# A change to a kernel

A Trainium2 kernel in raw Bass for eight cores. Each change is traced through the code before it is run; then its result is given, and at the end why.

## The inputs

From the reference program:

~~~python
D_MODEL = 2048
BATCH = 1
SEQ = 8192
DEPTH = 1
DEC_BATCH = 128
DEC_SEQ = 8
PAST_LEN = 8192
HEAD_DIM = 64
N_Q_HEADS = 16
N_KV_HEADS = 4
GROUP = N_Q_HEADS // N_KV_HEADS
ATTN_WIDTH = N_Q_HEADS * HEAD_DIM
KV_WIDTH = N_KV_HEADS * HEAD_DIM
WINDOW = 128
BLOCK = 128
CONV_CH = D_MODEL // 2
CONV_WIDTH = 31
D_FF = 256 * (-(-8 * D_MODEL // (3 * 256)))
ROPE_THETA = 10000.0
LN_EPS = 1e-5
ALPHA = (2 * DEPTH) ** 0.25
BETA = (8 * DEPTH) ** -0.25
ATTN_SCALE = HEAD_DIM ** -0.5
NEG = -1e30
N_IN = ATTN_WIDTH + 2 * KV_WIDTH + 2 * CONV_CH + 2 * D_MODEL
SPLITS = tuple(np.cumsum([ATTN_WIDTH, KV_WIDTH, KV_WIDTH, CONV_CH, CONV_CH, D_MODEL]).tolist())
def setup_inputs(seed: int = 0) -> dict:
    key = jax.random.key(seed)
    ks = jax.random.split(key, 26)
    nbuf = min(WINDOW, PAST_LEN)
    f32 = jnp.float32
    def nrm(k, shape, scale):
        return jax.random.normal(k, shape, f32) * scale
    return {
        "x_prompt": nrm(ks[0], (BATCH, SEQ, D_MODEL), 1.0),
        "x_sample": nrm(ks[1], (DEC_BATCH, DEC_SEQ, D_MODEL), 1.0),
        "c_prompt": nrm(ks[2], (BATCH, D_MODEL), 1.0),
        "c_sample": nrm(ks[3], (DEC_BATCH, D_MODEL), 1.0),
        "cache_k_win": nrm(ks[4], (DEPTH, DEC_BATCH, nbuf, N_KV_HEADS, HEAD_DIM), 1.0),
        "cache_v_win": nrm(ks[5], (DEPTH, DEC_BATCH, nbuf, N_KV_HEADS, HEAD_DIM), 1.0),
        "state_conv": nrm(ks[6], (DEPTH, DEC_BATCH, CONV_WIDTH - 1, CONV_CH), 0.5),
        "w_ada": nrm(ks[7], (DEPTH, D_MODEL, 6 * D_MODEL), 0.5 * D_MODEL ** -0.5),
        "b_ada": nrm(ks[8], (DEPTH, 6 * D_MODEL), 0.1),
        "w_in": nrm(ks[9], (DEPTH, D_MODEL, N_IN), D_MODEL ** -0.5),
        "attn_sinks": nrm(ks[10], (DEPTH, N_Q_HEADS), 0.5),
        "w_dw": nrm(ks[11], (DEPTH, CONV_WIDTH, CONV_CH), CONV_WIDTH ** -0.5),
        "b_dw": nrm(ks[12], (DEPTH, CONV_CH), 0.01),
        "cn_gain": 1.0 + nrm(ks[13], (DEPTH, CONV_CH), 0.01),
        "cn_bias": nrm(ks[14], (DEPTH, CONV_CH), 0.01),
        "w_br_attn": nrm(ks[15], (DEPTH, ATTN_WIDTH, D_MODEL), BETA * ATTN_WIDTH ** -0.5),
        "w_br_conv": nrm(ks[16], (DEPTH, CONV_CH, D_MODEL), BETA * CONV_CH ** -0.5),
        "w_out": nrm(ks[17], (DEPTH, D_MODEL, D_MODEL), BETA * D_MODEL ** -0.5),
        "ln1_gain": 1.0 + nrm(ks[18], (DEPTH, D_MODEL), 0.01),
        "ln1_bias": nrm(ks[19], (DEPTH, D_MODEL), 0.01),
        "w_ffn_gate": nrm(ks[20], (DEPTH, D_MODEL, D_FF), D_MODEL ** -0.5),
        "w_ffn_up": nrm(ks[21], (DEPTH, D_MODEL, D_FF), D_MODEL ** -0.5),
        "w_ffn_down": nrm(ks[22], (DEPTH, D_FF, D_MODEL), BETA * D_FF ** -0.5),
        "ln2_gain": 1.0 + nrm(ks[23], (DEPTH, D_MODEL), 0.01),
        "ln2_bias": nrm(ks[24], (DEPTH, D_MODEL), 0.01),
    }
~~~

## The kernel

This version passes the check below. Parts that the changes do not touch are left out, as marked.

~~~python
import numpy as np
from contextlib import ExitStack
import concourse.bass as bass
import concourse.mybir as mybir
from concourse.bass_utils import run_bass_kernel_spmd
F32 = mybir.dt.float32
BF16 = mybir.dt.bfloat16
AF = mybir.ActivationFunctionType
ALU = mybir.AluOpType
AX = mybir.AxisListType
D = 2048
NCORE = 8
ALPHA = 2.0 ** 0.25
EPS = 1e-5
# ... lines 15 to 21 stand in the diff
FT = [(0, 16), (16, 32), (32, 44)]
TILES = [8, 0, 1, 2, 3, 4, 5, 6, 7]
ALL = (0, 1, 2, 3, 4, 5, 6, 7)
ATT = [("s", n, 0) for n in range(4)] + [("p", b, i) for b in range(8) for i in range(4)]
NU = len(ATT)
def start_order():
    out, t = [], 0
    for k in range(16):
        out.append(("ada", k % 2, k // 2))
        while t < 10 and (t + 1) * 16 <= (k + 1) * 10:
# ... lines 32 to 49 stand in the diff
        out.append(("br", j))
        if j + 3 < 16:
            out.append(("gate", j + 3))
    return out
def ffn_units(th):
    lo, hi = FT[th]
    if th > 0:
        return [(j, c) for j in range(lo, hi) for c in range(3)]
    return [(0, 0), (0, 1), "T7", (1, 0), (1, 1), "T8", (0, 2), (1, 2)] + [(j, c) for j in range(2, hi) for c in range(3)]
# ... lines 59 to 65 stand in the diff
            out.append(("gate", j))
        elif j % 2 == 0:
            out.append(("brw", j // 2))
    out += [("wo", k) for k in range(5, 8)]
# ... lines 70 to 76 left out
class Flag:
    def __init__(self, sem, at):
        self.sem, self.at, self.n = sem, at, 0
    def up(self, ins, key=None):
        ins.then_inc(self.sem, 1)
        self.n += 1
        if key is not None:
            self.at[key] = self.n
    def note(self, key):
        self.at[key] = self.n
class Landed:
    def __init__(self, sem, at):
        self.sem, self.at, self.n = sem, at, 0
    def up(self, ins, key=None):
        ins.then_inc(self.sem, 16)
        self.n += 16
        if key is not None:
            self.at[key] = self.n
    def note(self, key):
        self.at[key] = self.n
class Lane:
    def __init__(self, e, flag, final):
        self.e, self.flag, self.final, self.seen = e, flag, final, {}
    def wait_ge(self, flag, key):
        value = flag.at[key] if self.final else flag.at.get(key, 0)
        if value > self.seen.get(id(flag), 0):
            self.seen[id(flag)] = value
            self.e.wait_ge(flag.sem, value)
# ... lines 105 to 107 left out
    def go(self, ins, key=None):
        self.flag.up(ins, key)
    def step(self, ins, key=None):
        if self.flag.n > 0:
            ins._wait_ge(self.flag.sem, self.flag.n)
        self.flag.up(ins, key)
def emit(nc, at, bank, final):
    def din(name, shape):
        return nc.dram_tensor(name, list(shape), F32, kind="ExternalInput").ap()
    def dout(name, shape):
        return nc.dram_tensor(name, list(shape), F32, kind="ExternalOutput").ap()
    def dtmp(name, shape):
        return nc.dram_tensor(name, list(shape), F32, kind="Internal").ap()
# ... lines 121 to 127 left out
    stconv = din("stconv", [16, 30, 1024])
    w1 = din("w1", [14, 128, 4096])
    wgt = din("wgt", [16, 128, 4096])
    wbr = din("wbr", [8, 128, 4096])
    wo = din("wo", [8, 128, 4096])
# ... lines 133 to 140 stand in the diff
    lngb = din("lngb", [4, D])
    ropec = din("ropec", [128, 1280])
    ropes = din("ropes", [128, 1280])
    flagd = din("flagd", [128, 1])
    identd = din("identd", [128, 128])
# ... lines 146 to 155 left out
    modD = dtmp("modD", [2, 17, D])
    x1D = dtmp("x1D", [9, 128, D])
    with ExitStack() as st:
        def flag(name):
            return Flag(st.enter_context(nc.semaphore(name)), at.setdefault(name, {}))
        def landed(name):
            return Landed(st.enter_context(nc.semaphore(name)), at.setdefault(name, {}))
        def place(name, shape, dt, off):
            return nc.alloc_sbuf_tensor_at(name, list(shape), dt, offset=off)
        pe_done, act_done, dve_done = flag("pe_done"), flag("act_done"), flag("dve_done")
        ring_in = [landed(f"ring{i}_in") for i in range(NRING)]
        wo_in = [landed(f"wo{i}_in") for i in range(5)]
        dx_in, du_in = landed("dx_in"), landed("du_in")
# ... lines 169 to 176 stand in the diff
        x1_out = [landed(f"x1_{i}_out") for i in range(3)]
        gs_in, gp_in, lng_in, g2_in, lng2_in = landed("gs_in"), landed("gp_in"), landed("lng_in"), landed("g2_in"), landed("lng2_in")
        xr_in = [landed(f"xr{t}_in") for t in range(9)]
        ps = [st.enter_context(nc.psum_tensor(f"ps{i}", [128, 512], F32)) for i in range(8)]
        M0 = 16512
        TAB = M0 + 12800
# ... lines 183 to 189 left out
        DG = RO + 10240
# ... lines 191 to 195 left out
        def small(name, shape, dt=F32):
            size = int(np.prod(shape[1:])) * (4 if dt == F32 else 2)
            t = place(name, shape, dt, cur[0])
            cur[0] += -(-size // 32) * 32
            assert cur[0] <= TAB
            return t
        identb = small("identb", [128, 128], BF16)
        onesf = small("onesf", [128, 128])
# ... lines 204 to 210 stand in the diff
        nsink = small("nsink", [128, 5, 4])
        flg = small("flg", [128, 1])
        eps_t = small("eps_t", [128, 1])
        stats = small("stats", [128, 4, 6])
        mv = small("mv", [128, 2])
        rstd0 = small("rstd0", [128, 2])
        nmr0 = small("nmr0", [128, 2])
# ... lines 218 to 225 stand in the diff
        uT = place("uT", [128, 16, 1280], BF16, UT)
        qT = place("qT", [128, 8, 1152], BF16, QO)
        gluT = place("gluT", [128, 8, 1056], BF16, GLU)
# ... lines 229 to 238 left out
        diag = place("diag", [128, 31, 128], BF16, DG)
# ... lines 240 to 242 left out
        P = [place(f"P{i}", [128, 4, 256], BF16, TM + 2048 * i) for i in range(2)]
        PT = place("PT", [128, 4, 2, 128], BF16, TM + 4096)
# ... lines 245 to 278 left out
        def pool_program(e):
            pool = Lane(e, None, final)
            def load(*key):
                n = SLOT[key]
                if n >= NRING:
                    pool.wait_ge(pe_done, ("ring", n - NRING))
# ... lines 285 to 296 left out
                elif kind == "gate":
                    src = wgt[key[1]]
                elif kind == "brw":
                    src = wbr[key[1]]
                elif kind == "wo":
                    src = wo[key[1]]
                elif kind == "gu":
                    src = w4[key[1]]
                elif kind == "dn":
                    src = w5[key[1] * 8 + key[2] * 2 + key[3]]
                else:
                    src = w5[16 + key[1]]
                ring_in[n % NRING].up(e.dma_start(out=ring[n % NRING][:], in_=src), n)
            ident_in.up(e.dma_start(out=identb[:], in_=identd), "ident")
            for key in ORDER:
# ... lines 312 to 326 left out
                if key == ("brw", 7):
                    pool.wait_ge(pe_done, ("gate", 15))
                    for k in range(3, 5):
                        wo_in[k].up(e.dma_start(out=woR[k][:], in_=wo[k]), "all")
                if key == ("gu", 36):
                    pool.wait_ge(pe_done, ("down", 1))
                    dx_in.up(e.dma_start(out=dxR[:], in_=w5[16]), "all")
            pool.wait_ge(pe_done, ("gu", 43))
            du_in.up(e.dma_start(out=duR[:], in_=w5[21]), "all")
# ... lines 336 to 342 stand in the diff
                    sp.wait_ge(xs_in[t % 2], t - 2)
                xs_in[t % 2].up(e.dma_start(out=xs[t % 2][:], in_=xin[t]), t)
                if t == 1:
                    const_in.up(e.dma_start(out=flg[:], in_=flagd))
# ... lines 347 to 359 stand in the diff
            sp.wait_ge(dve_done, "kf")
# ... lines 361 to 375 stand in the diff
            for t in range(8):
                gs_in.up(e.dma_start(out=g1s[t * 16:(t + 1) * 16, :], in_=modD[0, 1:17, :]), "all")
            lng_in.up(e.dma_start(out=gain1[:], in_=lngb[0:1, :].broadcast_to([128, D])))
            lng_in.up(e.dma_start(out=bias1[:], in_=lngb[1:2, :].broadcast_to([128, D])), "all")
            sp.wait_ge(pe_done, ("br", 15))
# ... lines 381 to 383 left out
            for p in range(9):
                sp.wait_ge(dve_done, ("x1", p))
                x1_out[p % 3].up(e.dma_start(out=x1D[TILES[p]], in_=XS[p % 3][:]), p)
                if p + 3 < 9:
                    sp.wait_ge(act_done, ("z1", p))
                    sp.wait_ge(x1_out[p % 3], p)
                    xres_in[p % 3].up(e.dma_start(out=XS[p % 3][:], in_=xin[TILES[p + 3] + 1]), p + 3)
            sp.wait_ge(act_done, ("z1", 8))
            sp.wait_ge(pe_done, ("T1", 8))
            for k in range(3):
                sp.wait_ge(x1_out[k], 6 + k)
            sp.wait_ge(pe_done, ("gu", 4))
# ... lines 396 to 398 left out
            for t in range(9):
                sp.wait_ge(pe_done, ("gu", 5 + t))
                xr_in[t].up(e.dma_start(out=XR[:, t, :], in_=x1D[t]), "all")
            sp.wait_ge(pe_done, ("gu", 20))
# ... lines 403 to 405 left out
            sp.wait_ge(du_in, "all")
            lng2_in.up(e.dma_start(out=gain2[:], in_=lngb[2:3, :].broadcast_to([128, D])))
            lng2_in.up(e.dma_start(out=bias2[:], in_=lngb[3:4, :].broadcast_to([128, D])), "all")
            for t in range(9):
                sp.wait_ge(dve_done, ("y", t))
                y_out.up(e.dma_start(out=y_main[t], in_=XR[:, t, :]), "all")
            sp.wait_ge(y_out, "all")
            sp.wait_ge(copy_out, "all")
            sp.wait_ge(kv_out, "all")
            sp.wait_ge(gf_out[0], 6)
            sp.wait_ge(gf_out[1], 7)
        def pe_program(e):
            pe = Lane(e, pe_done, final)
            cursor, holder = {}, {}
            def take(u, among=ALL):
# ... lines 421 to 423 left out
                if b in holder:
                    for reader in (act_done, dve_done):
                        if ("free", holder[b]) in reader.at:
                            pe.wait_ge(reader, ("free", holder[b]))
# ... lines 428 to 430 left out
            def slot(*key):
                n = SLOT[key]
                pe.wait_ge(ring_in[n % NRING], n)
                return ring[n % NRING]
            def release(*key):
                pe_done.note(("ring", SLOT[key]))
            def group(out, pairs, u=None):
                for i, (lhsT, rhs) in enumerate(pairs):
                    ins = e.matmul(out, lhsT=lhsT, rhs=rhs, start=(i == 0), stop=(i == len(pairs) - 1))
                if u is not None:
                    pe_done.up(ins, u)
            def ada_cols(v, b, among):
                r = slot("ada", v, b)[:].rearrange("p (k c) -> p k c", c=256)
                u = ("ada", v, b)
                p = ps[take(u, among)]
                for jj in range(2):
                    for kc in range(16):
# ... lines 448 to 459 stand in the diff
                    pv = ps[b][:].bitcast(BF16).rearrange("p (k c) -> p k c", c=128)
                    for k8 in range(8):
                        kc = half * 8 + k8
                        ins = e.transpose(out=pv[:, k8, :], in_=ztile[:, kc * 128:(kc + 1) * 128], identity=identb[:])
                    pe_done.up(ins, (*u, half))
                pe_done.note(u)
            pe.wait_ge(ident_in, "ident")
# ... lines 467 to 473 left out
            def proj(name, i, chunks, ws):
                r = slot(name, i) if i is not None else slot(name)
                rv = r[:].rearrange("p (k c) -> p k c", c=256)
                for c, (lo, hi) in enumerate(chunks):
                    for w in ws:
                        u = (name, i, c, w)
                        p = ps[take(u)]
                        for kc in range(16):
                            pe.wait_ge(dve_done, ("u", kc))
                            ins = e.matmul(p[:, 0:hi - lo], lhsT=rv[:, kc, w * 128:(w + 1) * 128], rhs=uT[:, kc, lo:hi],
# ... lines 484 to 531 left out
            def values(n):
# ... lines 533 to 535 left out
                pe.wait_ge(act_done, ("free", ("PT", n)))
                for h in range(4):
                    if kind == "p":
                        for kt in range(2):
                            ins = e.matmul(p[:, h * 64:(h + 1) * 64], lhsT=PT[:, h, kt, :], rhs=vb[:, b + kt, h * 64:(h + 1) * 64],
                                           start=(kt == 0), stop=(kt == 1))
                    else:
                        s = 4 * b + h
                        for g in range(4):
                            row = slice(32 * g, 32 * g + 32)
                            e.matmul(p[row, h * 64:(h + 1) * 64], lhsT=PT[:, h, 0, row], rhs=vcb[:, s, g * 64:(g + 1) * 64], start=True, stop=False)
                            ins = e.matmul(p[row, h * 64:(h + 1) * 64], lhsT=PT[:, h, 1, row], rhs=vb[:, 9, g * 64:(g + 1) * 64], start=False, stop=True)
                pe_done.up(ins, u)
            def turn_o(n):
                kind, b, i = ATT[n]
                u = ("OT", n)
                pv = ps[take(u, (5,))][:].bitcast(BF16)
                if kind == "p":
                    for gp in range(2):
                        ins = e.transpose(out=pv[:, gp * 128:(gp + 1) * 128], in_=Ob[:, gp * 128:(gp + 1) * 128], identity=identb[:])
                else:
                    for h in range(4):
                        for half in range(2):
                            ins = e.transpose(out=pv[half * 64:(half + 1) * 64, h * 128:(h + 1) * 128], in_=Ob[:, h * 64:(h + 1) * 64], identity=identb[:])
                pe_done.up(ins, u)
            def conv(i8, c, h):
                u = ("conv", i8, c)
                if h == 0:
                    p = ps[take(u, (6, 7))]
                else:
                    p = ps[bank[u]]
                pe.wait_ge(dve_done, ("diag", i8, h))
                npc = 384 if c < 2 else 256
                c0 = CH[c][0] - 126
                for w in range(16 * h, 31 if h else 16):
                    ins = e.matmul(p[:, 0:npc], lhsT=diag[:, w, :], rhs=gluT[:, i8, c0 + w:c0 + w + npc], start=(w == 0), stop=(w == 30),
                                   skip_group_check=True)
                    if c == 2:
# ... lines 574 to 585 stand in the diff
                    scores(n + 1)
                if n > 0:
                    pe.wait_ge(dve_done, ("free", ("O", n - 1)))
                    turn_o(n - 1)
# ... lines 590 to 597 stand in the diff
            pe.wait_ge(dve_done, ("free", ("O", NU - 1)))
            turn_o(NU - 1)
            for kind, j in gate_order():
                if kind == "gate":
# ... lines 602 to 615 left out
                else:
                    r = slot("brw", j // 2)[:].rearrange("p (j k c) -> p j k c", j=2, c=128)
                    pe.wait_ge(dve_done, ("free", ("OT", NU - 1)))
# ... lines 619 to 629 left out
            for p, t in enumerate(TILES):
                for n in range(4):
# ... lines 632 to 634 left out
                    for kc in range(16):
                        k = 2 * n + kc // 8
                        if k < 5:
                            pe.wait_ge(wo_in[k], "all")
# ... lines 639 to 647 left out
            for th in range(3):
# ... lines 649 to 664 left out
                if th < 2:
                    for n in range(4):
                        ra, rb = slot("dn", th, n, 0), slot("dn", th, n, 1)
                        for t in range(9):
                            u = ("dn", th, n, t)
                            pe.wait_ge(dve_done, ("hT", hi - 1, t // 3))
# ... lines 671 to 675 left out
                else:
                    def last(u, p, kcs, n, t):
                        for kc in kcs:
                            k = kc // 2
                            if k == 0:
                                pe.wait_ge(dx_in, "all")
                            elif k == 5:
                                pe.wait_ge(du_in, "all")
# ... lines 684 to 698 left out
        def act_program(e):
            act = Lane(e, act_done, final)
            def psum(u):
                act.wait_ge(pe_done, u)
                return ps[bank.get(u, 0)]
            act.wait_ge(const_in, "all")
            act.go(e.activation(out=csT[:].rearrange("p k c -> p (k c)"), in_=craw[:], func=AF.Silu), "silu")
            def z0(t):
# ... lines 707 to 709 left out
                if t >= 2:
                    act.wait_ge(pe_done, ("T0", t - 2))
# ... lines 712 to 738 left out
            def exps(n):
                m = n % 2
                act.wait_ge(dve_done, ("negm", n))
                for h in range(4):
                    p = ps[bank.get(("S", n, h), 0)]
                    act.go(e.activation(out=P[m][:, h, :], in_=p[:, 0:256], func=AF.Exp, bias=sx[:, m, 1, h:h + 1], scale=0.125,
                                        accum_out=sx[:, m, 3, h:h + 1]), ("free", ("S", n, h)))
# ... lines 746 to 752 stand in the diff
                    act.wait_ge(gf_out[1], 7)
                p = ps[bank.get(("conv", i8, c), 0)]
                act.go(e.activation(out=Y[:, i8, c, :], in_=p[:, 0:384], func=AF.Identity, bias=cvT[:, i8, 0:1], scale=1.0), ("free", ("conv", i8, c)))
                if k >= 2:
# ... lines 757 to 763 stand in the diff
                act.go(e.activation(out=PT[:].rearrange("p h k q -> p (h k q)"), in_=p[:].bitcast(BF16), func=AF.Copy), ("free", u))
                for i8, c in later:
                    conv(i8, c)
                later = [(a[0], a[1]) for kind, *a in PIECES[n] if kind == "conv" and a[2] == 1]
# ... lines 768 to 807 left out
            def turned1(p):
# ... lines 809 to 813 left out
                for k8 in range(8):
                    kc = 8 + k8
# ... lines 816 to 843 left out
        def dve_program(e):
            dve = Lane(e, dve_done, final)
            def psum(u):
                dve.wait_ge(pe_done, u)
# ... lines 848 to 850 left out
            dve.wait_ge(const_in, "all")
            dve.go(e.tensor_scalar(out=bT[:, 1, :], in0=bT[:, 1, :], scalar1=1.0, scalar2=None, op0=ALU.add))
            dve.go(e.tensor_scalar(out=bT[:, 3, :], in0=bT[:, 3, :], scalar1=1.0, scalar2=None, op0=ALU.add), "bT")
# ... lines 854 to 863 stand in the diff
                dve.go(e.tensor_copy(out=uT[:, 8:16, t * 128:(t + 1) * 128], in_=p[:].bitcast(BF16).rearrange("p (k c) -> p k c", c=128)), ("free", u))
            def stat(t):
                dve.wait_ge(xs_in[t % 2], t)
# ... lines 867 to 883 left out
            dve.wait_ge(act_done, ("free", ("T0", 9, 0)))
# ... lines 885 to 897 left out
                        dve.go(e.tensor_tensor(out=gluT[:, i8, lo - 96:hi - 96], in0=p[:, 0:hi - lo], in1=sgt[k % 2][:, 0:hi - lo], op=ALU.mult), ("free", u))
# ... lines 899 to 904 left out
                        dve.step(e.tensor_tensor(out=gf[i8 % 2][:], in0=p[:, 0:384], in1=sgt[k % 2][:, 0:384], op=ALU.mult), ("free", u))
# ... lines 906 to 908 left out
            dve.wait_ge(rope_in, "all")
            def rope(name, i, c, lo, hi, dst_a, dst_b, fp):
# ... lines 911 to 914 left out
                dve.go(e.tensor_tensor(out=rt[1][:, 0:n], in0=pa[:, 0:n], in1=rsin[:, lo:hi], op=ALU.mult), ("free", ua))
                pb = psum(ub)
                dve.go(e.tensor_tensor(out=rt[2][:, 0:n], in0=pb[:, 0:n], in1=rsin[:, lo:hi], op=ALU.mult))
                dve.go(e.tensor_tensor(out=rt[3][:, 0:n], in0=pb[:, 0:n], in1=rcos[:, lo:hi], op=ALU.mult), ("free", ub))
                dve.step(e.tensor_tensor(out=dst_a, in0=rt[0][:, 0:n], in1=rt[2][:, 0:n], op=ALU.subtract))
                dve.go(e.tensor_tensor(out=dst_b, in0=rt[3][:, 0:n], in1=rt[1][:, 0:n], op=ALU.add), ("rope", name, i, c))
                if fp:
                    dve.go(e.tensor_tensor(out=kf[:, 0, :], in0=rt[0][:, n - 256:n], in1=rt[2][:, n - 256:n], op=ALU.subtract))
# ... lines 923 to 931 stand in the diff
                                     in_=qT[:, :, 1024:1152].rearrange("p (i a) (t s) -> p a i t s", a=2, s=16)[:, ab, :, :, :]), "qs")
            def biggest(n):
                m = n % 2
                dve.wait_ge(pe_done, ("S", n))
# ... lines 936 to 953 left out
            def turned_o(n):
                kind, b, i = ATT[n]
                u = ("OT", n)
                pv = psum(u)[:].bitcast(BF16)
                if kind == "p":
                    dve.go(e.tensor_copy(out=qT[:, 2 * i:2 * i + 2, b * 128:(b + 1) * 128], in_=pv[:, 0:256].rearrange("p (g q) -> p g q", g=2)), ("free", u))
# ... lines 960 to 994 stand in the diff
                if n + 1 < NU:
                    biggest(n + 1)
                if n > 0:
                    turned_o(n - 1)
                for i8, c in older:
# ... lines 1000 to 1020 stand in the diff
                    recip(n + 1)
            norm(NU - 1)
            for i8, c in older + later:
                sums(i8, c)
# ... lines 1025 to 1028 left out
                dve.step(e.tensor_copy(out=cm[:, c, :], in_=pm[:, 0:384]), ("free", ("stat", c, 0)))
                dve.step(e.tensor_tensor(out=cr[:, c, :], in0=cm[:, c, :], in1=cm[:, c, :], op=ALU.mult))
                pq = psum(("stat", c, 1))
                dve.step(e.tensor_tensor(out=cr[:, c, :], in0=pq[:, 0:384], in1=cr[:, c, :], op=ALU.subtract), ("free", ("stat", c, 1)))
                dve_done.note(("cvar", c))
            for c in range(3):
                dve.wait_ge(act_done, ("croot", c))
                dve.go(e.reciprocal(out=cr[:, c, :], in_=cr[:, c, :]))
                for i8 in range(8):
# ... lines 1038 to 1043 stand in the diff
                    pa = psum(ua)
                    dve.wait_ge(act_done, ("free", ("gate", j, 1, c)))
                    dve.step(e.tensor_tensor(out=tA[:], in0=pa[:, 0:384], in1=sg[j % 3][:, 0, c * 384:(c + 1) * 384], op=ALU.mult), ("free", ua))
                    pc = psum(uc)
                    dve.go(e.tensor_tensor(out=tB[:], in0=pc[:, 0:384], in1=sg[j % 3][:, 1, c * 384:(c + 1) * 384], op=ALU.mult), ("free", uc))
# ... lines 1049 to 1053 left out
                dve.step(e.tensor_tensor(out=tW[:], in0=p[:], in1=G[:, cs], op=ALU.mult), ("free", u))
                dve.fence()
                dve.go(e.scalar_tensor_tensor(out=X[:, cs], in0=X[:, cs], scalar=first, in1=tW[:], op0=ALU.mult, op1=ALU.add, accum_out=col), key)
            def mean(pp, src, nsrc, dst, key):
                if nsrc > 1:
                    dve.step(e.tensor_reduce(out=ln[:, pp, 4:5], in_=src, axis=AX.X, op=ALU.add))
                    src = ln[:, pp, 4:5]
# ... lines 1061 to 1068 left out
            def before1(p):
                pp = p % 2
                dve.wait_ge(act_done, ("var1", p))
                dve.wait_ge(lng_in, "all")
# ... lines 1073 to 1097 left out
            for p in range(9):
                t = TILES[p]
                dve.wait_ge(gs_in if t == 8 else gp_in, "all")
# ... lines 1101 to 1113 left out
            def mult(j, c):
                k = FIDX[(j, c)]
                u = ("gu", j, c, 1)
                dve.wait_ge(act_done, ("free", ("gu", j, c, 0)))
                p = psum(u)
                jj = j % 16
                dve.go(e.tensor_tensor(out=hT[:, jj, c * 384:(c + 1) * 384], in0=p[:, 0:384], in1=(tA if k % 2 == 0 else tB)[:], op=ALU.mult), ("free", u))
                dve_done.note(("hT*", k))
                dve_done.note(("hT", j, c))
            for th in range(3):
# ... lines 1124 to 1129 left out
                if th < 2:
                    if th == 0:
                        dve.wait_ge(g2_in, "all")
                    for n in range(4):
                        cs = slice(n * 512, (n + 1) * 512)
                        for t in range(9):
                            u = ("dn", th, n, t)
                            p = psum(u)
                            if th == 0:
                                dve.wait_ge(xr_in[t], "all")
                            dve.step(e.tensor_tensor(out=tW[:], in0=p[:], in1=(g2s if t == 8 else g2p)[:, cs], op=ALU.mult), ("free", u))
# ... lines 1141 to 1145 left out
            def after(t):
                pp = t % 2
                dve.wait_ge(act_done, ("var3", t))
                dve.wait_ge(lng2_in, "all")
# ... lines 1150 to 1165 left out
    at, bank = {}, {}
# ... lines 1167 to 1184 left out
def kernel(x_prompt, x_sample, c_prompt, c_sample, cache_k_win, cache_v_win, state_conv,
# ... lines 1186 to 1197 left out
    w1 = np.stack([_tile_w(w_in0[:, cols], 256)[0] for cols in glu + [ks, np.arange(1280, 1536)] + qs])
    wgt = np.stack([_tile_w(w_in0[:, np.concatenate([3584 + np.arange(j * 128, (j + 1) * 128), 5632 + np.arange(j * 128, (j + 1) * 128)])], 256)[0]
                    for j in range(16)])
    rows = np.concatenate([((2 * gp + x) * 4 + i) * 64 + head for i in range(4) for gp in range(2) for x in range(2)])
    wba, wbc = f(w_br_attn)[0][rows], f(w_br_conv)[0]
    wbr = np.stack([_tile_units([m[:, j * 128:(j + 1) * 128] for j in (2 * p, 2 * p + 1) for m in (wba, wbc)]) for p in range(8)])
    wo = f(w_out)[0].reshape(2, 8, 128, 4, 512).transpose(3, 0, 2, 1, 4).reshape(8, 128, 4096)
    wg, wu = f(w_ffn_gate)[0], f(w_ffn_up)[0]
    w4 = np.stack([_tile_units([wg[:, j * 128:(j + 1) * 128], wu[:, j * 128:(j + 1) * 128]]) for j in range(44)])
    wd = f(w_ffn_down)[0].reshape(44, 128, D)
    w5 = np.concatenate([wd[0:32].reshape(2, 2, 8, 128, 4, 512).transpose(0, 4, 1, 3, 2, 5).reshape(16, 128, 4096),
# ... lines 1209 to 1216 stand in the diff
    sinkd = np.concatenate([sinkp, sinks], axis=1).reshape(128, 20)
    wdwd = f(w_dw)[0].reshape(31, 8, 128).transpose(2, 1, 0).reshape(128, 248)
    cvd = np.stack([f(b_dw)[0], f(cn_gain)[0], f(cn_bias)[0]]).reshape(3, 8, 128).transpose(2, 1, 0).reshape(128, 24)
    lngb = np.stack([f(ln1_gain)[0], f(ln1_bias)[0], f(ln2_gain)[0], f(ln2_bias)[0]])
    identd = np.eye(128, dtype=np.float32)
# ... lines 1222 to 1233 left out
    for c in range(NCORE):
# ... lines 1235 to 1238 left out
        pos = np.concatenate([c * 1024 - 128 + np.arange(1152), 8192 + np.arange(128) // 16])
        ang = pos.astype(np.float32)[None, :] * inv[np.arange(128) % 32][:, None]
        maskd = np.concatenate([m_prev, m_own, m_none if c == 0 else m_prev, m_own], axis=1)
        m = dict(xin=xin, cT=cvec.reshape(17, 16, 128).transpose(2, 1, 0).reshape(128, 272), kcTd=halves(ck),
# ... lines 1243 to 1249 stand in the diff
    if "nc" not in _CACHE:
        _CACHE["nc"] = build_nc()
    res = run_bass_kernel_spmd(_CACHE["nc"], in_maps, core_ids=list(range(NCORE)))
# ... lines 1253 to 1267 left out
    return tuple(np.ascontiguousarray(a).astype(np.float32) for a in out)
~~~

## The check

Each version is built for the chip and then run in the instruction-level simulator with its race detector on. The run must end, and the outputs must be finite and agree with the reference within bounds. A version can fail by a data race, a semaphore race, a deadlock, NaN or inf, wrong values, a read of memory that it has not written, or a refusal by the build. The simulator fills memory that was never written with NaN and refuses most reads of bytes that still belong to an earlier tile.

## Change 1, to the kernel above

~~~diff
--- before.py
+++ after.py
@@ -15,7 +15,6 @@
 NEG = -1e30
 RT2048 = 2048.0 ** 0.5
 NRING = 4
-NBSL = 5
 CH = [(128, 512), (512, 896), (896, 1280)]
 GCH = [(96, 512), (512, 896), (896, 1280)]
 KCH = [(0, 512), (512, 896), (896, 1280)]
@@ -32,18 +31,27 @@
             out.append(("T", t))
             t += 1
     return out
+CORD = (1, 2, 0, 3, 4, 5, 6, 7)
 def pieces():
-    late = [("ada", 2, b) for b in range(8)] + [("ada", v, b) for b in range(8) for v in (3, 4)] + [("ada", 5, b) for b in range(8)]
-    conv = [("conv", i8, c, h) for i8 in range(8) for c in range(3) for h in range(2)]
-    steps = [late[2 * n:2 * n + 2] for n in range(4)]
-    late = late[8:]
-    mixed = []
-    for k in range(24):
-        mixed += [conv[2 * k], conv[2 * k + 1], late[k]]
+    def rows(v):
+        out = []
+        for b in range(8):
+            out.append(("ada", v, b))
+            if b > 1 and b % 2 == 0:
+                out.append(("row", v, b // 2 - 1))
+        return out + [("row", v, 3)]
+    late = rows(2) + [("ada", v, b) for b in range(8) for v in (3, 4)] + rows(5)
+    conv = [("conv", i8, c, h) for i8 in CORD for c in range(3) for h in range(2)]
+    steps = [late[0:2], conv[0:2]]
+    late, conv = late[2:], conv[2:]
+    for n in (3, 3, 2, 2):
+        steps.append(conv[:n] + late[:2])
+        late, conv = late[2:], conv[n:]
+    nl, nc = len(late), len(conv)
     for n in range(32):
-        steps.append(mixed[72 * n // 32:72 * (n + 1) // 32])
+        steps.append(conv[nc * n // 32:nc * (n + 1) // 32] + late[nl * n // 32:nl * (n + 1) // 32])
     return steps
-PIECES = pieces()
+PRE_A, PRE_B, *PIECES = pieces()
 def gate_order():
     out = [("gate", 0), ("gate", 1), ("gate", 2)]
     for j in range(16):
@@ -59,7 +67,7 @@
 def ring_order():
     out = [("ada", v, b) for kind, v, b in [x for x in start_order() if x[0] == "ada"]]
     out += [("glu", i) for i in range(8)] + [("k",), ("v",)] + [("q", i) for i in range(4)]
-    for step in PIECES:
+    for step in [PRE_A, PRE_B] + PIECES:
         out += [p for p in step if p[0] == "ada"]
     for kind, j in gate_order():
         if kind == "gate":
@@ -133,8 +141,7 @@
     w4 = din("w4", [44, 128, 4096])
     w5 = din("w5", [22, 128, 4096])
     wa = din("wa", [48, 128, 4096])
-    badaT = din("badaT", [128, 64])
-    badar = din("badar", [2, D])
+    badaT = din("badaT", [128, 96])
     sinkd = din("sinkd", [128, 20])
     wdwd = din("wdwd", [128, 8 * 31])
     cvd = din("cvd", [128, 24])
@@ -169,8 +176,7 @@
         const_in, ident_in, mask_in, rope_in = landed("const_in"), landed("ident_in"), landed("mask_in"), landed("rope_in")
         state_in, cache_in = landed("state_in"), landed("cache_in")
         xs_in = [landed(f"xs{i}_in") for i in range(2)]
-        bsl_in = [landed(f"bsl{i}_in") for i in range(NBSL)]
-        row_out = [landed(f"row{i}_out") for i in range(2)]
+        row_out = landed("row_out")
         gf_out = [landed(f"gf{i}_out") for i in range(2)]
         kv_out, copy_out, y_out = landed("kv_out"), landed("copy_out"), landed("y_out")
         xres_in = [landed(f"xres{i}_in") for i in range(3)]
@@ -204,7 +210,9 @@
         csT = small("csT", [128, 16, 17], BF16)
         mod1 = small("mod1", [128, 2, 16, 17])
         mod2 = small("mod2", [128, 2, 16, 17])
-        bT = small("bT", [128, 4, 16])
+        mod3 = small("mod3", [128, 2, 16, 17])
+        bT = small("bT", [128, 6, 16])
+        identf = small("identf", [128, 128])
         wdwT = small("wdwT", [128, 8, 31])
         cvT = small("cvT", [128, 8, 3])
         sink = small("sink", [128, 5, 4])
@@ -218,8 +226,7 @@
         sx = small("sx", [128, 2, 6, 4])
         rs = small("rs", [128, 2, 4])
         ln = small("ln", [128, 2, 12])
-        rowsb = [small(f"rowsb{i}", [17, 256]) for i in range(2)]
-        bsl = [small(f"bsl{i}", [17, 256]) for i in range(2)] + [place(f"bsl{i}", [17, 256], F32, TAB + 1024 * (i - 2)) for i in range(2, NBSL)]
+        rowq = place("rowq", [17, 512], F32, TAB)
         tA = place("tA", [128, 384], F32, TAB)
         tB = place("tB", [128, 384], F32, TAB + 1536)
         tW = place("tW", [128, 512], F32, TAB)
@@ -336,7 +343,7 @@
         def sp_program(e):
             sp = Lane(e, None, final)
             const_in.up(e.dma_start(out=craw[:], in_=cT))
-            const_in.up(e.dma_start(out=bT[:], in_=badaT.rearrange("p (v c) -> p v c", v=4)))
+            const_in.up(e.dma_start(out=bT[:], in_=badaT.rearrange("p (v c) -> p v c", v=6)))
             for t in range(10):
                 if t >= 2:
                     sp.wait_ge(act_done, ("z", t - 2))
@@ -347,13 +354,9 @@
                     const_in.up(e.dma_start(out=wdwT[:], in_=wdwd.rearrange("p (i w) -> p i w", w=31)))
                     const_in.up(e.dma_start(out=cvT[:], in_=cvd.rearrange("p (i w) -> p i w", w=3)))
                     const_in.up(e.dma_start(out=sink[:], in_=sinkd.rearrange("p (i w) -> p i w", w=4)), "all")
+            rope_in.up(e.dma_start(out=identf[:], in_=identd))
             rope_in.up(e.dma_start(out=rcos[:], in_=ropec))
             rope_in.up(e.dma_start(out=rsin[:], in_=ropes), "all")
-            def bias_slice(k):
-                c0 = (k % 8) * 256
-                bsl_in[k % NBSL].up(e.dma_start(out=bsl[k % NBSL][:], in_=badar[k // 8:k // 8 + 1, c0:c0 + 256].broadcast_to([17, 256])), k)
-            for k in range(NBSL):
-                bias_slice(k)
             for i8 in range(8):
                 sp.wait_ge(dve_done, ("gf", i8))
                 gf_out[i8 % 2].up(e.dma_start(out=cnew[i8], in_=gf[i8 % 2][:, 226:384]), i8)
@@ -361,15 +364,11 @@
             kv_out.up(e.dma_start(out=knew, in_=kf[:]))
             sp.wait_ge(act_done, "vf")
             kv_out.up(e.dma_start(out=vnew, in_=vf[:]), "all")
-            for k in range(NBSL, 16 + NBSL):
-                sp.wait_ge(dve_done, ("row", k - NBSL))
-                c0 = ((k - NBSL) % 8) * 256
-                row_out[(k - NBSL) % 2].up(e.dma_start(out=modD[(k - NBSL) // 8, :, c0:c0 + 256], in_=rowsb[(k - NBSL) % 2][:]), k - NBSL)
-                if k < 16:
-                    sp.wait_ge(bsl_in[k % NBSL], k - NBSL)
-                    bias_slice(k)
-            for k in range(2):
-                sp.wait_ge(row_out[k], 14 + k)
+            for g in range(2):
+                for q in range(4):
+                    sp.wait_ge(dve_done, ("row", g, q))
+                    row_out.up(e.dma_start(out=modD[g, :, q * 512:(q + 1) * 512], in_=rowq[:]), (g, q))
+            sp.wait_ge(row_out, (1, 3))
             sp.wait_ge(act_done, ("convT", 2, 7))
             xres_in[0].up(e.dma_start(out=XS[0][:], in_=xin[9]), 0)
             sp.wait_ge(pe_done, ("gate", 15))
@@ -448,12 +447,14 @@
                         ins = e.matmul(p[:, jj * 32:jj * 32 + 17], lhsT=r[:, kc, jj * 128:(jj + 1) * 128], rhs=csT[:, kc, :], start=(kc == 0), stop=(kc == 15))
                 pe_done.up(ins, u)
                 release("ada", v, b)
-            def ada_rows(v, b, among):
-                r = slot("ada", v, b)[:].rearrange("p (k c) -> p k c", c=256)
-                u = ("ada", v, b)
+            def gate_row(v, q, among):
+                u = ("row", v, q)
                 p = ps[take(u, among)]
-                group(p[0:17, 0:256], [(csT[:, kc, :], r[:, kc, :]) for kc in range(16)], u)
-                release("ada", v, b)
+                for b in (2 * q, 2 * q + 1):
+                    pe.wait_ge(dve_done, ("free", ("ada", v, b)))
+                for k in range(4):
+                    ins = e.matmul(p[0:17, k * 128:(k + 1) * 128], lhsT=mod3[:, v // 4, 4 * q + k, :], rhs=identf[:], start=True, stop=True)
+                pe_done.up(ins, u)
             def turn(u, ztile):
                 for half in range(2):
                     b = take((*u, half))
@@ -574,12 +575,17 @@
                         ins = e.matmul(p[:, 256:384], lhsT=diag[:, w, :], rhs=gs[:, i8, w * 16:w * 16 + 128], start=False, stop=(w == 30),
                                        skip_group_check=True)
                 pe_done.up(ins, (*u, h))
+            for v, b in [a[1:] for a in PRE_A]:
+                ada_cols(v, b, (4,))
+            pe.wait_ge(rope_in, "all")
             pe.wait_ge(mask_in, "all")
             pe.wait_ge(cache_in, "all")
             pe.wait_ge(state_in, "all")
             pe.wait_ge(act_done, ("v", 9))
             pe.wait_ge(dve_done, "qs")
             scores(0)
+            for i8, c, h in [a[1:] for a in PRE_B]:
+                conv(i8, c, h)
             for n in range(NU):
                 turn_p(n)
                 if n + 1 < NU:
@@ -590,8 +596,8 @@
                 for kind, *a in PIECES[n]:
                     if kind == "conv":
                         conv(*a)
-                    elif a[0] in (2, 5):
-                        ada_rows(*a, (4,))
+                    elif kind == "row":
+                        gate_row(*a, (4,))
                     else:
                         ada_cols(*a, (4,))
                 values(n)
@@ -746,7 +752,7 @@
                 act_done.note(("exp", n))
                 act.go(e.activation(out=sx[:, m, 4, :], in_=sx[:, m, 2, :], func=AF.Exp), ("esk", n))
             def conv(i8, c):
-                k = 3 * i8 + c
+                k = 3 * CORD.index(i8) + c
                 act.wait_ge(pe_done, ("conv", i8, c, 1))
                 if k == 0:
                     act.wait_ge(gf_out[0], 6)
@@ -757,7 +763,7 @@
                     act.wait_ge(dve_done, ("sum", k - 2))
                 act.step(e.activation(out=sq[k % 2][:], in_=Y[:, i8, c, :], func=AF.Square), ("sq", k))
             exps(0)
-            later = []
+            later = [(a[0], a[1]) for kind, *a in PRE_B if a[2] == 1]
             for n in range(NU):
                 u = ("PT", n)
                 p = psum(u)
@@ -854,10 +860,10 @@
             dve.go(e.tensor_scalar(out=nsink[:], in0=sink[:], scalar1=-1.0, scalar2=None, op0=ALU.mult))
             def ada_cols(v, b):
                 u = ("ada", v, b)
-                dst, src = (mod1, v) if v < 2 else (mod2, v - 3)
+                dst, src, row = {0: (mod1, 0, 0), 1: (mod1, 1, 1), 2: (mod3, 0, 4), 3: (mod2, 0, 2), 4: (mod2, 1, 3), 5: (mod3, 1, 5)}[v]
                 p = psum(u)
                 dve.go(e.tensor_tensor(out=dst[:, src, 2 * b:2 * b + 2, :], in0=p[:, 0:64].rearrange("p (j c) -> p j c", j=2)[:, :, 0:17],
-                                       in1=bT[:, 2 * (v > 1) + src, 2 * b:2 * b + 2].unsqueeze(2).to_broadcast([128, 2, 17]), op=ALU.add), ("free", u))
+                                       in1=bT[:, row, 2 * b:2 * b + 2].unsqueeze(2).to_broadcast([128, 2, 17]), op=ALU.add), ("free", u))
             def turned0(t):
                 u = ("T0", t, 1)
                 p = psum(u)
@@ -923,9 +929,21 @@
                     dve.go(e.tensor_tensor(out=kf[:, 1, :], in0=rt[3][:, n - 256:n], in1=rt[1][:, n - 256:n], op=ALU.add), "kf")
             for c, (lo, hi) in enumerate(KCH):
                 rope("k", None, c, lo, hi, kT[:, 0, lo:hi], kT[:, 1, lo:hi], c == 2)
+            def diagonal(i8, h):
+                lo, hi = (0, 16) if h == 0 else (16, 31)
+                at = CORD.index(i8)
+                if at > 0:
+                    dve.wait_ge(pe_done, ("conv", CORD[at - 1], 2, h))
+                dve.go(e.tensor_tensor(out=diag[:, lo:hi, :], in0=identb[:].unsqueeze(1).to_broadcast([128, hi - lo, 128]),
+                                       in1=wdwT[:, i8, lo:hi].unsqueeze(2).to_broadcast([128, hi - lo, 128]), op=ALU.mult), ("diag", i8, h))
             for i in range(4):
                 for c, (lo, hi) in enumerate(CH):
                     rope("q", i, c, lo, hi, qT[:, 2 * i, lo - 128:hi - 128], qT[:, 2 * i + 1, lo - 128:hi - 128], False)
+                if i == 1:
+                    dve.wait_ge(ident_in, "ident")
+                    dve.wait_ge(kv_out, "all")
+                if 1 <= i < 3:
+                    diagonal(CORD[0], i - 1)
             dve.fence()
             for ab in range(2):
                 dve.go(e.tensor_copy(out=qs[:, ab, :, :].rearrange("p s (i t) -> p i t s", i=4),
@@ -960,35 +978,25 @@
                 else:
                     dst = qT[:, :, 1024:1152].rearrange("p (i g) (t s) -> p g i t s", g=2, s=16)
                     src = pv[:, 0:512].rearrange("p (h g x i t) -> p h g x i t", h=4, g=2, x=2, i=4)
-                    for h in range(4):
-                        for x in range(2):
-                            half = slice(64 * x, 64 * x + 64)
-                            for g in range(2):
-                                dve.go(e.tensor_copy(out=dst[half, g, :, :, 4 * b + h], in_=src[half, h, g, x, :, :]), ("free", u))
+                    for x in range(2):
+                        half = slice(64 * x, 64 * x + 64)
+                        for g in range(2):
+                            dve.go(e.tensor_copy(out=dst[half, g, :, :, 4 * b:4 * b + 4].rearrange("p i t h -> p h i t"), in_=src[half, :, g, x, :, :]), ("free", u))
             def sums(i8, c):
-                k = 3 * i8 + c
+                k = 3 * CORD.index(i8) + c
                 dve.wait_ge(act_done, ("sq", k))
-                if i8 == 0:
+                if k < 3:
                     dve.step(e.tensor_copy(out=ysum[:, c, :], in_=Y[:, i8, c, :]))
                     dve.go(e.tensor_copy(out=ysq[:, c, :], in_=sq[k % 2][:]), ("sum", k))
                 else:
                     dve.step(e.tensor_tensor(out=ysum[:, c, :], in0=ysum[:, c, :], in1=Y[:, i8, c, :], op=ALU.add))
                     dve.go(e.tensor_tensor(out=ysq[:, c, :], in0=ysq[:, c, :], in1=sq[k % 2][:], op=ALU.add), ("sum", k))
-            def diagonal(i8, h):
-                lo, hi = (0, 16) if h == 0 else (16, 31)
-                if i8 > 0:
-                    dve.wait_ge(pe_done, ("conv", i8 - 1, 2, h))
-                dve.go(e.tensor_tensor(out=diag[:, lo:hi, :], in0=identb[:].unsqueeze(1).to_broadcast([128, hi - lo, 128]),
-                                       in1=wdwT[:, i8, lo:hi].unsqueeze(2).to_broadcast([128, hi - lo, 128]), op=ALU.mult), ("diag", i8, h))
             dve.wait_ge(mask_in, "all")
-            dve.wait_ge(ident_in, "ident")
+            for v, b in [a[1:] for a in PRE_A]:
+                ada_cols(v, b)
             biggest(0)
             recip(0)
-            dve.wait_ge(kv_out, "all")
-            diagonal(0, 0)
-            diagonal(0, 1)
-            older, later = [], []
-            rows = 0
+            older, later = [], [(a[0], a[1]) for kind, *a in PRE_B if a[2] == 1]
             for n in range(NU):
                 if n > 0:
                     norm(n - 1)
@@ -1000,21 +1008,20 @@
                     sums(i8, c)
                 older, later = later, []
                 for kind, *a in PIECES[n]:
-                    if kind == "ada" and a[0] in (2, 5):
-                        u = ("ada", *a)
-                        dve.wait_ge(bsl_in[rows % NBSL], rows)
-                        if rows >= 2:
-                            dve.wait_ge(row_out[rows % 2], rows - 2)
+                    if kind == "row":
+                        u = ("row", *a)
+                        g, q = a[0] // 4, a[1]
+                        if g + q > 0:
+                            dve.wait_ge(row_out, (g, q - 1) if q > 0 else (0, 3))
                         p = psum(u)
-                        dve.go(e.tensor_tensor(out=rowsb[rows % 2][:], in0=p[0:17, 0:256], in1=bsl[rows % NBSL][:], op=ALU.add), ("free", u))
-                        dve_done.note(("row", rows))
-                        rows += 1
+                        dve.go(e.tensor_copy(out=rowq[:], in_=p[0:17, :]), ("free", u))
+                        dve_done.note(("row", g, q))
                     elif kind == "ada":
                         ada_cols(*a)
                     elif kind == "conv":
                         i8, c, h = a
-                        if c == 2 and i8 < 7:
-                            diagonal(i8 + 1, h)
+                        if c == 2 and i8 != CORD[-1]:
+                            diagonal(CORD[CORD.index(i8) + 1], h)
                         if h == 1:
                             later.append((i8, c))
                 if n + 1 < NU:
@@ -1038,6 +1045,7 @@
                     dve.step(e.tensor_tensor(out=Y[:, i8, c, :], in0=Y[:, i8, c, :], in1=cm[:, c, :], op=ALU.subtract))
                     dve.step(e.tensor_tensor(out=Y[:, i8, c, :], in0=Y[:, i8, c, :], in1=cr[:, c, :], op=ALU.mult), ("cnorm", c, i8))
             dve.wait_ge(act_done, ("convT", 2, 7))
+            dve.wait_ge(row_out, (1, 3))
             for j in range(16):
                 for c in range(3):
                     ua, uc = ("br", j, c, 0), ("br", j, c, 1)
@@ -1209,8 +1217,7 @@
                          wd[32:44].reshape(6, 2, 128, D).transpose(0, 2, 1, 3).reshape(6, 128, 4096)])
     wa = _tile_w(f(w_ada)[0], 256)
     ba = f(b_ada)[0].reshape(6, D)
-    badaT = ba[[0, 1, 3, 4]].reshape(4, 16, 128).transpose(2, 0, 1).reshape(128, 64)
-    badar = ba[[2, 5]]
+    badaT = ba[[0, 1, 3, 4, 2, 5]].reshape(6, 16, 128).transpose(2, 0, 1).reshape(128, 96)
     sk = f(attn_sinks)[0].reshape(4, 4)
     sinkp = np.broadcast_to(sk.T[None], (128, 4, 4))
     sinks = np.broadcast_to(np.repeat(sk.reshape(16), 8)[:, None, None], (128, 1, 4))
@@ -1243,7 +1250,7 @@
                  vcd=cv.reshape(16, 128, 256).transpose(1, 0, 2).reshape(128, -1),
                  stTd=stc.reshape(16, 30, 8, 128).transpose(3, 2, 1, 0).reshape(128, 8, 480),
                  cachek=ck.reshape(16, 128, 256), cachev=cv.reshape(16, 128, 256), stconv=stc,
-                 w1=w1, wgt=wgt, wbr=wbr, wo=wo, w4=w4, w5=w5, wa=wa, badaT=badaT, badar=badar, sinkd=sinkd, wdwd=wdwd, cvd=cvd, lngb=lngb,
+                 w1=w1, wgt=wgt, wbr=wbr, wo=wo, w4=w4, w5=w5, wa=wa, badaT=badaT, sinkd=sinkd, wdwd=wdwd, cvd=cvd, lngb=lngb,
                  ropec=np.cos(ang), ropes=np.sin(ang), flagd=np.full((128, 1), 0.0 if c == 0 else 1.0), identd=identd,
                  maskd=maskd, mscd=mscd, msnd=msnd)
         in_maps.append({k: np.ascontiguousarray(v, dtype=np.float32) for k, v in m.items()})
~~~

### Trace

1. The hunks, in order.
   - `NBSL` is removed. `CORD`, a new `pieces()`, and `PRE_A, PRE_B, *PIECES` are added. `ring_order` walks the two pre-steps.
   - `badaT` grows to [128, 96] and `badar` goes. `bsl_in` and the two-entry `row_out` become one `row_out`.
   - `mod3` and `identf` are added and `bT` grows to 6 rows. `rowsb`/`bsl` become `rowq` at TAB.
   - SP: `identf` load on `rope_in`; bias slices removed; eight row stores.
   - PE: `ada_rows` becomes `gate_row` (bank 4); `PRE_A` and `PRE_B` are issued around `scores(0)`.
   - ACT: `k` follows `CORD`; `later` is seeded.
   - DVE: `ada_cols` takes six v's; `diagonal` moves into the q loop; `turned_o` merges copies; `sums` and rows change; a `row_out` wait precedes the br loop.
   - Host: `badaT` is reordered and `badar` is dropped.

2. Does the schedule have 36 entries? `rows(2)` gives 8 ada and 4 row, the v=3,4 part 16, `rows(5)` 12, so `late` is 40; `conv` is 48. The steps are PRE_A, PRE_B, four, then 32, 38 in all, leaving 36 = NU. The four take 10 convs and 8 late items, leaving 36 and 30. The final slices end at `nc` and `nl`, so nothing is lost. `nc` is local here. Order in `rows`: ada 0,1,2,row0,3,4,row1,5,6,row2,7,row3; each row follows its two ada pieces.

3. Ring order: the ada keys go in as PRE_A, then PIECES, which is the order in which PE calls `slot` and `release`. The v sequence is unchanged, 32 keys. Pool lines 312 to 326 are left out; no printed line ties a load to the removed names.

4. Space: the smalls in bytes before the change are 256+512+544+2176+2176+256+992+96+96+96+32+32+96+32+32+32+192+32+96 = 7776, plus 4096 for two `rowsb` and two `bsl`, total 11872. After: 7776+2176 (`mod3`)+128 (`bT`)+512 (`identf`) = 10592. This shrinks, so `assert cur[0] <= TAB` still holds.

5. Is `mod3` right? Host order `[0, 1, 3, 4, 2, 5]` puts v=2 at row 4 and v=5 at row 5; the map uses `2: (mod3, 0, 4)` and `5: (mod3, 1, 5)`. v=3,4 stay on rows 2,3, and the add of 1.0 stays on rows 1 and 3, the scales. `gate_row` reads `mod3[:, v // 4, 4 * q + k, :]`: v=2 gives 0, v=5 gives 1. Chunk 4q+k was written by ada b = 2q or 2q+1, and PE waits for `("free", ("ada", v, b))` of both.

6. `gate_row` operands: lhsT [128,17] fp32, rhs `identf` [128,128] fp32, out [17,128] in a 512-column bank. Four matmuls with `start=True` share one bank. The Trainium skill's PSUM page says `first_mm` clears bits, not data; nothing accumulates afterwards, so all 512 columns survive. `identf` is loaded fp32 to fp32 from SP, no cast, and PE runs `pe.wait_ge(rope_in, "all")` (48) before any row. DVE reads `p[0:17, :]`, fully written.

7. Row store: row (0,0) has no wait; (0,1) waits (0,0); (1,0) waits (0,3); (1,3) waits (1,2). SP issues each DMA after `("row", g, q)`. One DMA at a time uses `row_out`, values 16 to 128, so no foreign increments can fill a wait; the skill's DMA page asks for the full 16 and that is what is waited for. Columns `q*512` match chunks 4q..4q+3. SP waits (1,3) before reading `modD`.

8. `rowq` at TAB overlays `tA`, `tB` and `tW`. Can `tA` overwrite it while the last DMA reads? `dve.wait_ge(row_out, (1, 3))` precedes the br loop. The old `bsl` 2 to 4 occupied TAB to TAB+3072 through the same phase, and `rowq` needs 2048 of that. Other placements there are left out.

9. Early diagonals: q loop i=1 waits `ident_in` and `kv_out`, builds `diagonal(1, 0)`; i=2 builds `diagonal(1, 1)`. Deadlock? `kv_out` needs the gf stores, `kf` (k ropes, earlier on DVE) and `vf` from ACT after the v projection, which PE issues before q. No cycle. Could `diag` cover rope scratch still used by q ropes 2 and 3? DG is RO+10240, the size of two 5120-byte rope tables if they start at RO. The placements of `rt` and the tables are left out, so this is unproved, but nothing printed shows an overlap.

10. First PE trips: PRE_A ada (2,0),(2,1) on bank 4; the second take waits for DVE's free of the first, done before `biggest(0)` and after `qs`, which needs only q. DVE issues in that same order. `scores(0)` follows and then conv (1,0) halves, whose diagonals are made in the q loop. State, cache and mask waits all stay ahead of PRE_B.

11. Conv pipeline. k0 = (1,0) goes in PRE_B; PIECES[0] has (1,1,0),(1,1,1),(1,2,0); PIECES[1] has (1,2,1),(2,0,0),(2,0,1); PIECES[2] has both halves of (2,1); PIECES[3] both of (2,2).
    - Banks alternate over 6 and 7. In PIECES[0] (1,2,0) needs k0 freed: ACT does it at n=0 after PT(0), and `turn_p(0)` precedes the pieces.
    - In PIECES[1] k3 needs k1 freed: ACT n=1 after PT(1). Good.
    - `diagonal(2, 0)` comes from DVE step 0 and `diagonal(2, 1)` from step 1's first piece, after PE's (1,2,1). PE's (2,0,1) waits for it, while DVE before that piece needs only `biggest(2)`, `turned_o(0)` and `sums` of k0, all issued earlier by PE and ACT.

12. ACT's `("sum", k - 2)`: at n=2 ACT runs k2 and k3. k3 wants sum 1, which DVE makes in step 2 from `older`, before `recip(3)`. DVE needs scores(3), issued after `turn_p(2)`, whose `exps(2)` is printed as earlier work than PT(2). No cycle. At n=3 k4 wants sum 2, in DVE step 3. Later steps carry one or two halves and are slacker.

13. Seeds agree: ACT `later` runs (1,0) at n=0; DVE moves it to `older` at n=0 and sums it at n=1. k<3 is CORD[0], so `ysum`/`ysq` start with a copy. The last index is still i8=7, k=23.

14. Same step, ada then row: PE row waits for DVE's ada free; both engines take convs first, then late items in one order. Closed. The local `at` in `diagonal` shadows the dictionary only inside that function.

15. `turned_o`: `dst[half, g, :, :, 4b:4b+4]` as p h i t is 64×4×4×8, and `src[half, :, g, x]` has the same shape with partitions matched; three free dims. It reads bf16 from PSUM and writes SBUF, which the skill's PSUM page permits. Four copies cover the old sixteen.

16. Earlier writes: `Y[:, 1]` and most of `Y[:, 2]`, `sq` and `ysum` are now written in the sample steps, where there were no convs. ACT still waits for both `gf_out` at k=0, and `Y[:, 0]` comes only after PIECES[4], past the sample values. Placements are left out, so an overlap with sample data cannot be excluded.

17. Weighing: no printed line fails. The riskiest new access is the row path through one `rowq` at TAB, closed by `dve.wait_ge(row_out, (1, 3))`. Residual risk lies in unseen placements for the early diagonals and conv buffers. The forecast is a pass.

Verdict before the run: it passes the check (chance of passing: 73 in 100).

### Result

The version passed the check. It also gave the right result on a Trainium2 chip.

## Why change 1 passed

A near version failed with a data race:

~~~text
RaceCondition: Single-core race (core 0)
WRITE(tA_65) without proper synchronization with prior op READ(rowq_64) that updates row_out to 128, but this WRITE only waited on row_out >= 112. The prior op is SDMA packets on HWDGE queue of SP (qSPDynamicHW) engines 0 (#36 on engine 0).
Prior Instruction I-665 :  SP DMACopy out=[dt.float32@modD_set+36352:[[2048, 17], [1, 512]]] in=[dt.float32@rowq_64_set:[[512, 17], [1, 512]]] queue=qSPDynamicHW mode=Copy oob_is_err=True cce_op=AluOpType.bypass single_packet=False ant_dge_precooked=True  update:S[row_out]+=16
[cut]
~~~

From that version to this one:

~~~diff
--- before.py
+++ after.py
@@ -1046,4 +1046,5 @@
                     dve.step(e.tensor_tensor(out=Y[:, i8, c, :], in0=Y[:, i8, c, :], in1=cr[:, c, :], op=ALU.mult), ("cnorm", c, i8))
             dve.wait_ge(act_done, ("convT", 2, 7))
+            dve.wait_ge(row_out, (1, 3))
             for j in range(16):
                 for c in range(3):
~~~

`rowq = place("rowq", [17, 512], F32, TAB)` shares its address with `tA`, and its 2048 bytes also cover the first 512 of `tB`. SP stores `rowq` eight times, raising `row_out` from 16 to 128. DVE waits before refilling it: the last fill, (1,3), waits for (1,2), which is 112. Nothing then made DVE wait for the eighth store itself.

The near version shows this gap. Its message names the write to `tA` against the DMA read of `rowq` that "updates row_out to 128", while the write "only waited on row_out >= 112". The one line that differs, `dve.wait_ge(row_out, (1, 3))` ahead of the br loop, raises the wait to 128. SP's own wait for (1,3) holds SP only, and the `convT` wait supplied no such order, as the message shows.

The rule comes from the message and agrees with the Trainium skill's DMA page: data is known to be done only at the full count. Before change 1 the stored buffers, `rowsb`, were small tiles outside TAB. The `bsl` tiles there were read by DVE itself after `bsl_in`, so no row store read that place.

The trace in hindsight. The forecast was right. Step 8 decided it: it asked whether `tA` can overwrite `rowq` during the last DMA and closed it with the right line.

Step 10 is false in "which needs only q": DVE reaches `qs` after the q loop, which also waits for `ident_in` and `kv_out`. Step 11 is false in "needs only `biggest(2)`, `turned_o(0)` and `sums` of k0": `norm(0)` comes first in DVE's step 1. PE issues `values(0)` before PIECES[1], so no cycle arises. Step 12 is false in "is printed as earlier work than PT(2)": only the call `exps(0)` is printed, and any later call of `exps` is among the left-out lines.

Steps 3, 9, 12 and 16 leaned on left-out lines. The pass settles their doubts for the simulator: no race was reported for the early diagonals or conv buffers. The chip run gave the right result.

To carry over. When a buffer that DMAs store from is moved onto the address of a later scratch tile, check that the engine writing the scratch waits for the last store's full count, since the waits between refills stop one store short.
